# A change to a kernel

A Trainium2 kernel in raw Bass. Each change is traced through the code before it is run; then its result is given, and at the end why.

## The inputs

From the reference program:

~~~python
D_MODEL = 1024
BATCH = 1
SEQ = 128
DEPTH = 2
DEC_BATCH = 1
DEC_SEQ = 2048
PAST_LEN = 256
GRID_W = 64
N_MIXERS = 2
N_ATTN_LAYERS = (DEPTH + 1) // 2
N_MLSTM_LAYERS = DEPTH // 2
HEAD_DIM = 64
N_HEADS = D_MODEL // HEAD_DIM
N_KV_HEADS = N_HEADS // 4
GROUP = N_HEADS // N_KV_HEADS
WINDOW = 128
QBLK = 128
KWIN = QBLK + 2 * WINDOW
ROPE_BASE = 10000.0
ATTN_Q_DIM = N_HEADS * HEAD_DIM
ATTN_KV_DIM = N_KV_HEADS * HEAD_DIM
ATTN_IN_DIM = 2 * ATTN_Q_DIM + 2 * ATTN_KV_DIM
M_HEADS = 8
M_HD = D_MODEL // M_HEADS
M_DIM = M_HEADS * M_HD
M_CHUNK = 64
M_IN_DIM = 5 * M_DIM + 4 * M_HEADS
EPS = 1e-6
kernel_name = 'hybrid_dit_swa_mlstm_step'
_drawn_inputs = setup_inputs
def setup_inputs(seed: int = 0) -> dict:
    key = jax.random.key(seed)
    ks = jax.random.split(key, 24)
    def nrm(k, shape, s):
        return s * jax.random.normal(k, shape, dtype=jnp.float32)
    D = D_MODEL
    i_bias = nrm(ks[19], (N_MLSTM_LAYERS, 2, M_HEADS), 0.1)
    f_bias = 3.0 + nrm(ks[20], (N_MLSTM_LAYERS, 2, M_HEADS), 0.5)
    b_gates = jnp.stack([i_bias[:, 0], f_bias[:, 0], i_bias[:, 1], f_bias[:, 1]], axis=1).reshape(N_MLSTM_LAYERS, 4 * M_HEADS)
    return {
        'x_prompt': nrm(ks[0], (BATCH, SEQ, D), 1.0),
        'x_sample': nrm(ks[1], (DEC_BATCH, DEC_SEQ, D), 1.0),
        'cache_k': nrm(ks[2], (DEC_BATCH, N_ATTN_LAYERS, PAST_LEN, N_KV_HEADS, HEAD_DIM), 1.0),
        'cache_v': nrm(ks[3], (DEC_BATCH, N_ATTN_LAYERS, PAST_LEN, N_KV_HEADS, HEAD_DIM), 1.0),
        'state_C': nrm(ks[4], (DEC_BATCH, N_MLSTM_LAYERS, 2, M_HEADS, M_HD, M_HD), 0.5),
        'state_n': nrm(ks[5], (DEC_BATCH, N_MLSTM_LAYERS, 2, M_HEADS, M_HD), 0.5),
        'state_m': nrm(ks[6], (DEC_BATCH, N_MLSTM_LAYERS, 2, M_HEADS), 0.5),
        'c': nrm(ks[7], (DEC_BATCH, D), 1.0),
        'c_ctx': nrm(ks[8], (D,), 1.0),
        'attn_norm_w': 1.0 + nrm(ks[9], (N_ATTN_LAYERS, D), 0.02),
        'attn_ada_w': nrm(ks[10], (N_ATTN_LAYERS, D, 3 * D), 0.5 * D ** -0.5),
        'attn_ada_b': nrm(ks[11], (N_ATTN_LAYERS, 3 * D), 0.02),
        'attn_w_in': nrm(ks[12], (N_ATTN_LAYERS, D, ATTN_IN_DIM), D ** -0.5),
        'attn_sink': nrm(ks[13], (N_ATTN_LAYERS, N_HEADS), 0.5),
        'attn_w_out': nrm(ks[14], (N_ATTN_LAYERS, ATTN_Q_DIM, D), ATTN_Q_DIM ** -0.5),
        'mlstm_norm_w': 1.0 + nrm(ks[15], (N_MLSTM_LAYERS, D), 0.02),
        'mlstm_ada_w': nrm(ks[16], (N_MLSTM_LAYERS, D, 3 * D), 0.5 * D ** -0.5),
        'mlstm_ada_b': nrm(ks[17], (N_MLSTM_LAYERS, 3 * D), 0.02),
        'mlstm_w_in': nrm(ks[18], (N_MLSTM_LAYERS, D, M_IN_DIM), D ** -0.5),
        'mlstm_b_gates': b_gates,
        'mlstm_w_out': nrm(ks[21], (N_MLSTM_LAYERS, M_DIM, D), M_DIM ** -0.5),
        'final_norm_w': 1.0 + nrm(ks[22], (D,), 0.02),
    }
def setup_inputs(seed=0):
    import zlib
    import numpy as np
    out = dict(_drawn_inputs(seed))
    spreads = {}
    factors = {'state_m': 11.548,
     'attn_norm_w': 2.898,
     'attn_sink': 64.0,
     'final_norm_w': 21.443,
     'cache_k': 8.0,
     'cache_v': 8.0,
     'state_C': 3.294,
     'state_n': 3.922}
    for name, (base, spread) in spreads.items():
        noise = np.random.default_rng([zlib.crc32(name.encode()), seed]).standard_normal(out[name].shape)
        drawn = base * np.exp(spread * noise) if base else spread * noise
        out[name] = __import__('jax').numpy.asarray(drawn.astype(out[name].dtype))
    for name, factor in factors.items():
        out[name] = (out[name] * factor).astype(out[name].dtype)
    return out
~~~

## The kernel

This version passes the check below. Parts that the changes do not touch are left out, as marked.

~~~python
from contextlib import ExitStack
import concourse.bass as bass
from concourse import mybir
F32 = mybir.dt.float32
F32R = mybir.dt.float32r
BF16 = mybir.dt.bfloat16
ALU = mybir.AluOpType
ACT = mybir.ActivationFunctionType
AX = mybir.AxisListType
ds = bass.ds
P = 128
D = 1024
KT = D // P
SAMPLE = 2048
NS = SAMPLE // P
CTX = NS
NT = NS + 1
T = NT * P
PAST = 256
HD = 64
# ... lines 21 to 27 left out
NG = len(GROUPS)
KPAD = PAST
KLAT = KPAD + P
KREQ = KLAT + SAMPLE + P
KCOLS = KREQ + P
VT_LAT = KLAT // P
VT_REQ = KREQ // P
VTILES = KCOLS // P
# ... lines 36 to 51 left out
def at(n):
    return n + 1
def settle(E, eng):
    eng.sem_inc(E.s_tick, 1)
class NormTranspose:
    def __init__(self, E, ctx, layer, src, src_ready):
        nc = E.nc
        self.E, self.layer, self.src, self.src_ready = E, layer, src, src_ready
        sb = lambda n, s, d=F32: ctx.enter_context(nc.sbuf_tensor(f"{n}{layer}", s, d))
        sem = lambda n: E.semaphore(f"{n}{layer}")
# ... lines 62 to 75 left out
        self.bank = [E.bank[4:6], E.bank[6:8]]
# ... lines 77 to 82 left out
    def act_stats(self, eng, n, j):
        self.src_ready(eng, n, j)
        eng.wait_ge(self.s_tp, free(n))
        eng.activation(self.xn[j][:, :], self.src[j][:, :], ACT.Square,
                       accum_out=self.ss[:, j:j + 1]).then_inc(self.s_sq, 1)
        eng.wait_ge(self.s_sq, over(n))
        eng.wait_ge(self.s_rs, free(n))
        eng.activation(self.std[:, j:j + 1], self.ss[:, j:j + 1], ACT.Sqrt,
                       bias=self.E.eps[:, 0:1], scale=1.0 / D).then_inc(self.s_std, 1)
# ... lines 92 to 100 left out
    def pe_transpose(self, eng, n, j):
# ... lines 102 to 104 left out
        for k in range(KT):
            out = self.bank[j][k // 4][:, (k % 4) * P:(k % 4 + 1) * P]
            last = eng.transpose(out, self.xn[j][:, k * P:(k + 1) * P], self.E.ident[:, :])
        last.then_inc(self.s_tp, 1)
    def act_modulate(self, eng, n, j, cond):
        E, l = self.E, self.layer
        eng.wait_ge(self.s_tp, over(n))
        eng.wait_ge(self.s_lo, free(n))
        for k in range(4):
            last = eng.activation(self.htmp[j][:, k, :], self.bank[j][0][:, k * P:(k + 1) * P],
                                  ACT.Identity, bias=E.hshift[:, l, cond, k:k + 1],
                                  scale=E.hscale[:, l, cond, k:k + 1])
        last.then_inc(self.s_ha, 1)
    def dve_modulate(self, eng, n, j, cond):
        E, l = self.E, self.layer
        eng.wait_ge(self.s_tp, over(n))
        for k in range(4, KT):
            last = eng.tensor_scalar(self.htmp[j][:, k, :], self.bank[j][1][:, (k - 4) * P:(k - 3) * P],
# ... lines 123 to 134 left out
def phase_pre(E):
    nc = E.nc
    with ExitStack() as ctx:
        sb = lambda n, s, d=F32: ctx.enter_context(nc.sbuf_tensor(n, s, d))
        sem = lambda n: E.semaphore(n)
# ... lines 140 to 166 left out
        with nc.Block() as block:
# ... lines 168 to 305 left out
            def _(pe):
                pe.sem_inc(N.s_tp, 2)
                pe.wait_ge(s_const, 96)
                pe.transpose(vecps[:, 0:48], vecrows[:, :], E.ident[0:48, 0:48]).then_inc(s_vec, 1)
                pe.wait_ge(s_ck, 64)
                for t in range(2):
                    for h in range(NKV):
                        ins = pe.transpose(E.bank[4 + t][:, h * P:(h + 1) * P],
                                           ckr[:, t, h, :, :].rearrange("p r d -> p (r d)"), E.ident[:, :])
                    ins.then_inc(s_ckt, 1)
                pe.wait_ge(s_silu, 7)
                def turn(n):
                    layer, c = n // 6, n % 6
                    pe.wait_ge(s_row, n + 1)
                    if layer == 1:
                        pe.wait_ge(s_mod, 1)
                    for b in range(4):
                        at0 = ((c % 2) * 4 + b) * 33
                        ins = pe.transpose(modps[c // 2][:, at0:at0 + 33], mod_rows[c % 2][:, b * P:(b + 1) * P],
                                           E.ident[0:33, 0:33])
                    ins.then_inc(s_turned, 1)
                for n in range(12):
# ... lines 328 to 335 left out
                    if 1 <= c <= 4:
                        turn(n - 1)
                pe.wait_ge(s_ckc, 1)
                pair_loop(pe, lambda n, j, i, last: N.pe_transpose(pe, n, j))
class Projection:
    def __init__(self, E, ctx, tag, blocks_per_iter):
        nc = E.nc
        self.E, self.B = E, blocks_per_iter
        sb = lambda n, s, d=F32: ctx.enter_context(nc.sbuf_tensor(f"{tag}_{n}", s, d))
        sem = lambda n: E.semaphore(f"{tag}_{n}")
# ... lines 346 to 353 left out
    def sp_load(self, sp, n, pieces):
        sp.wait_ge(self.s_lo, at(n * 2))
        settle(self.E, sp)
        for c0, src in pieces:
            w = src.shape[-1]
            sp.dma_start(self.raw[:, :, c0:c0 + w], src).then_inc(self.s_raw, 16)
    def pool_hi(self, pool, n, loads):
        pool.wait_ge(self.s_raw, at(loads * 16))
        for half in range(2):
# ... lines 363 to 366 left out
            settle(self.E, pool)
            k = slice(4 * half, 4 * half + 4)
            pool.tensor_copy(self.hi[:, k, :], self.raw[:, k, :]).then_inc(self.s_hi, 1)
    def act_hi(self, act, n, loads):
        act.wait_ge(self.s_raw, at(loads * 16))
        for half in range(2):
# ... lines 373 to 376 left out
            k = slice(4 * half, 4 * half + 4)
            act.copy(self.hi[:, k, :], self.raw[:, k, :]).then_inc(self.s_hi, 1)
    def dve_lo(self, dve, n):
        for half in range(2):
            dve.wait_ge(self.s_hi, at(n * 2 + half + 1))
            k = slice(4 * half, 4 * half + 4)
            dve.tensor_tensor(self.lo[:, k, :], self.raw[:, k, :], self.hi[:, k, :],
                              ALU.subtract).then_inc(self.s_lo, 1)
    def pe_unit(self, pe, n, g, bank):
        E = self.E
        t0, t1 = GROUPS[g]
        tok = slice(t0 * P, t1 * P)
# ... lines 389 to 398 left out
def phase_attn(E):
    nc = E.nc
    SWAP = [(p + 16) % 32 for p in range(32)]
    with ExitStack() as ctx:
# ... lines 403 to 416 stand in the diff
        negm = sb("negm", [P, 2, 2])
        rsum = sb("rsum", [P, 2, 2])
# ... lines 419 to 425 stand in the diff
        (s_shuf, s_cos, s_rope, s_gth, s_release, s_kdup, s_vT, s_vS, s_kvo, s_kvst, s_ckl, s_cvl,
         s_const, s_pad, s_sin) = (sem(x) for x in (
# ... lines 428 to 438 stand in the diff
        ROPES = 3 * NG
        def kv_columns(kv):
            return [(0, w_in[:, :, ds(kv * HD + 2 * D, HD)]), (HD, w_in[:, :, ds(kv * HD + (2 * D + NKV * HD), HD)])]
# ... lines 442 to 447 stand in the diff
            return t0 * P, lat * P, (t1 - t0) * P - lat * P
        E.start_at_one()
        with nc.Block() as block:
            @block.sync
            def _(sp):
                sp.dma_start(sink[:, :], E.a["attn_sink"].partition_broadcast(P)).then_inc(s_const, 16)
                J.sp_load(sp, 0, kv_columns(0))
                def head(kv, last):
                    rope = 0
                    def load_weights(m):
                        col = (0 if kinds[m] == "q" else D) + (m - 1) // 2 * P
                        J.sp_load(sp, kv * 5 + m, [(0, w_in[:, :, ds(kv * (2 * P) + col, P)])])
                    for m, kind in enumerate(kinds):
                        if m < 4:
                            load_weights(m + 1)
                        if kind == "kv":
                            sp.wait_ge(s_S, at(kv * (2 * NU)))
                            settle(E, sp)
                            with nc.allow_non_contiguous_dma(reason="rows of one head"):
# ... lines 467 to 474 stand in the diff
                                b = rope % 2
                                if rope >= 2:
                                    sp.wait_ge(s_rope, at(kv * ROPES + rope - 1))
                                else:
# ... lines 479 to 481 left out
                        if kind == "kv":
                            sp.wait_ge(s_kvo, at(kv * 2 + 2))
                            settle(E, sp)
                            with nc.allow_non_contiguous_dma(reason="rows of one head"):
                                sp.dma_start(E.new_k[:, ds(kv * HD, HD)], kvout[:, 0, :]).then_inc(s_kvst, 16)
                                sp.dma_start(E.new_v[:, ds(kv * HD, HD)], kvout[:, 1, :]).then_inc(s_kvst, 16)
                        if kind == "g":
                            sub = m // 2 - 1
                            if sub == 1 and not last:
                                J.sp_load(sp, kv * 5 + 5, kv_columns(kv + 1))
                            sp.wait_ge(s_og, at(kv * (2 * NT) + (sub + 1) * NT))
                            sp.dma_start(E.ogT_dram[ds(kv * 2 + sub, 1), :, :].rearrange("a p t -> (a p) t"), gT[:, :]).then_inc(s_ogst, 16)
                all_heads(sp, NKV, head)
                sp.wait_ge(s_ogst, at(16 * 2 * NKV))
                sp.wait_ge(s_kvst, at(32 * NKV))
            @block.gpsimd
# ... lines 498 to 505 stand in the diff
                    for m, kind in enumerate(kinds):
# ... lines 507 to 520 stand in the diff
                        rows, dst, off = (HD, kT, KLAT) if kind == "kv" else (P, qT, 0)
                        for g in range(NG):
                            t0, wl, wc = lat_ctx(g)
                            b = rope % 2
                            if g == NG - 1:
# ... lines 526 to 528 left out
                            prod = pool.tensor_tensor(shuf[b][0:rows, 0:wl], shuf[b][0:rows, 0:wl],
                                                      cs[b][0:rows, 1, 0:wl], ALU.mult)
                            prod.then_inc(s_sin, 1)
                            pool.wait_ge(s_sin, at(kv * ROPES + rope + 1))
                            o = dst[0:rows, off + t0:off + t0 + wl]
                            pool.tensor_tensor(o, o, shuf[b][0:rows, 0:wl], ALU.add).then_inc(s_rope, 1)
# ... lines 535 to 537 left out
            def _(act):
                act.wait_ge(s_const, at(16))
                act.mul(nsink[:, :], sink[:, :], -1.0).then_inc(s_const, 1)
                with act.Fori(0, NKV) as kv:
                    for g in range(NG):
# ... lines 543 to 546 left out
                        ins = act.copy(kT[HD:P, KLAT + t0:KLAT + t0 + wl], kT[0:HD, KLAT + t0:KLAT + t0 + wl])
                        if wc:
                            act.copy(kT[HD:P, KREQ:KREQ + P], kT[0:HD, KREQ:KREQ + P]).then_inc(s_kdup, 1)
                        else:
                            ins.then_inc(s_kdup, 1)
                    act.wait_ge(s_pv, at(kv * (2 * NT)))
                    for r, (a, z) in enumerate(VGROUPS):
# ... lines 554 to 564 stand in the diff
                    act.copy(kvout[:, 0, :], E.bank[7][:, 0:HD]).then_inc(s_kvo, 1)
                    act.copy(kvout[:, 1, :], E.bank[6][:, 0:HD]).then_inc(s_kvo, 1)
                    for sub in range(2):
                        for g in range(NG):
                            t0, t1 = GROUPS[g]
# ... lines 570 to 572 left out
                            act.wait_ge(J.s_unit, at(kv * (5 * NG) + u + 1))
                            act.wait_ge(s_release, at(kv * (5 * NG) + u - 1))
                            act.activation(gth[e][:, 0:w], E.bank[u % 4][:, 0:w], ACT.Tanh, scale=0.5).then_inc(s_gth, 1)
                        base = kv * (2 * NU) + sub * NU
                        bbase = kv * (2 * NT) + sub * NT
# ... lines 578 to 607 stand in the diff
                def rope_unit(kv, rope, u, rows, dst, off, req, g):
                    t0, wl, wc = lat_ctx(g)
                    b = rope % 2
                    bank = E.bank[u % 4]
                    dve.wait_ge(J.s_unit, at(kv * (5 * NG) + u + 1))
                    dve.wait_ge(s_rope, at(kv * ROPES + (rope - 1 if rope >= 2 else 0)))
                    settle(E, dve)
                    dve.stream_shuffle(shuf[b][0:rows, 0:wl], bank[0:rows, 0:wl], SWAP).then_inc(s_shuf, 1)
                    dve.wait_ge(s_cs[b], at(kv * (16 * (8 - b)) + 16 * (rope // 2 + 1)))
                    ins = dve.tensor_tensor(dst[0:rows, off + t0:off + t0 + wl], bank[0:rows, 0:wl],
                                            cs[b][0:rows, 0, 0:wl], ALU.mult)
                    ins.then_inc(s_cos, 1)
                    if wc:
                        ins = dve.tensor_copy(dst[0:rows, req:req + P], bank[0:rows, wl:wl + P])
                    return ins
                J.dve_lo(dve, 0)
                def head(kv, last):
                    rope = 0
                    for m, kind in enumerate(kinds):
                        for g in range(NG):
# ... lines 628 to 630 left out
                            tok = slice(t0 * P, t1 * P)
                            if g == NG - 1 and m < 4:
                                J.dve_lo(dve, kv * 5 + m + 1)
                            if kind == "kv":
                                if g == 0:
                                    dve.wait_ge(s_ogst, at(kv * 32))
                                    dve.wait_ge(s_S, at(kv * (2 * NU)))
                                rope_unit(kv, rope, u, HD, kT, KLAT, KREQ, g)
                                dve.tensor_copy(gT[HD:P, tok], E.bank[u % 4][HD:P, 0:w]).then_inc(s_release, 1)
                                rope += 1
                            elif kind == "q":
                                if g == 0 and m == 3:
                                    dve.wait_ge(s_S, at(kv * (2 * NU) + NU))
                                ins = rope_unit(kv, rope, u, P, qT, 0, CTX * P, g)
                                if lat_ctx(g)[2]:
                                    ins.then_inc(s_release, 1)
                                else:
                                    dve.wait_ge(s_cos, at(kv * ROPES + rope + 1))
                                    dve.sem_inc(s_release, 1)
                                rope += 1
                            else:
# ... lines 652 to 654 left out
                                if g == 0 and m == 4:
                                    dve.wait_ge(s_ogst, at(kv * 32 + 16))
                                dve.wait_ge(s_gth, at(kv * (2 * NG) + (m // 2 - 1) * NG + g + 1))
                                dve.scalar_tensor_tensor(gT[:, tok], gth[e][:, 0:w], 1.0, E.bank[u % 4][:, 0:w],
                                                         ALU.add, ALU.mult).then_inc(s_release, 1)
# ... lines 660 to 662 left out
                        base = kv * (2 * NU) + sub * NU
                        bbase = kv * (2 * NT) + sub * NT
                        def softmax_max(w):
                            b, hh = w // 2, w % 2
                            head = kv * 4 + (2 * sub + hh)
                            dve.wait_ge(s_S, at(base + w + 1))
                            dve.tensor_reduce(mx[:, w % 2:w % 2 + 1], scores_of(w), AX.X, ALU.max).then_inc(s_mx, 1)
                            dve.wait_ge(s_mx, at(base + w + 1))
                            dve.wait_ge(s_p, at(base + (2 * b - 2 if b >= 2 else 0)))
                            dve.wait_ge(s_sarg, at(bbase + (b - 1 if b >= 2 else 0)))
                            dve.tensor_scalar(negm[:, b % 2, hh:hh + 1], mx[:, w % 2:w % 2 + 1], -(HD ** -0.5),
                                              nsink[:, ds(head, 1)], ALU.mult, ALU.min).then_inc(s_nm, 1)
                            if hh == 1:
                                dve.wait_ge(s_nm, at(base + w + 1))
# ... lines 677 to 715 stand in the diff
            def _(pe):
                pe.wait_ge(s_pad, at(4))
                with pe.Fori(0, NKV) as kv:
                    for m, kind in enumerate(kinds):
                        for g in range(NG):
# ... lines 721 to 723 left out
                            if u < 4 and m == 0:
                                pe.wait_ge(s_p, at(kv * (2 * NU)))
                            if m == 3:
                                pe.wait_ge(s_p, at(kv * (2 * NU) + NU))
                            J.pe_unit(pe, kv * 5 + m, g, E.bank[u % 4])
# ... lines 729 to 736 stand in the diff
                                    ins = pe.transpose(E.bank[4 + r][:, (t - a) * HD:(t - a + 1) * HD],
                                                       gT[HD:P, t * P:(t + 1) * P], E.ident[HD:P, HD:P])
                                ins.then_inc(s_vT, 1)
                            pe.wait_ge(s_kdup, at(kv * NG + NG))
                            pe.transpose(E.bank[7][:, 0:P], kT[:, KREQ:KREQ + P], E.ident[:, :]).then_inc(s_vT, 1)
# ... lines 742 to 744 left out
                        base = kv * (2 * NU) + sub * NU
                        bbase = kv * (2 * NT) + sub * NT
                        pe.wait_ge(s_rope, at(kv * ROPES + NG * (2 + sub)))
                        pe.wait_ge(s_release, at(kv * (5 * NG) + NG * (m + 1)))
                        if sub == 0:
                            pe.wait_ge(s_kdup, at(kv * NG + NG))
# ... lines 751 to 800 stand in the diff
    with ExitStack() as ctx:
        sb = lambda n, s, d=F32: ctx.enter_context(nc.sbuf_tensor(f"{n}_out{layer}", s, d))
        sem = lambda n: E.semaphore(f"{n}_out{layer}")
        w = sb("w", [P, KT, D])
        og = [sb(f"og{j}", [P, KT, P]) for j in range(2)]
# ... lines 806 to 811 left out
        s_og = [sem(f"og_loaded{j}") for j in range(2)]
# ... lines 813 to 830 left out
        def split_hi(act, n, j, i):
            act.wait_ge(s_og[j], i * 16 + 16)
            act.wait_ge(s_y, free(n))
            act.copy(og_hi[j][:, :, :], og[j][:, :, :]).then_inc(s_oghi, 1)
# ... lines 835 to 839 left out
        with nc.Block() as block:
            @block.sync
            def _(sp):
# ... lines 843 to 845 left out
                for s in s_st:
                    sp.sem_inc(s, 1)
                def tile(n, j, i, last):
                    sp.wait_ge(s_oglo if last_layer else s_y, free(n))
                    settle(E, sp)
                    with nc.allow_non_contiguous_dma(reason="512-byte rows"):
                        sp.dma_start(og[j][:, :, :], E.ogT_dram[:, :, ds(n * P, P)].rearrange("k p t -> p k t")).then_inc(s_og[j], 16)
                    sp.wait_ge(x_read, free(n))
                    settle(E, sp)
                    sp.wait_ge(s_st[j], i * 16 + 1)
                    settle(E, sp)
                    if last_layer:
                        src = E.x1_dram[ds(n * P, P), :]
                    else:
                        src = E.a["x_prompt"][0] if last else E.x_tile(n)
                    sp.dma_start(xb[j][:, :], src).then_inc(s_x[j], 16)
                    if last:
# ... lines 863 to 868 left out
            def _(pool):
                pool.sem_inc(s_x1, 2)
                if not last_layer:
                    pool.sem_inc(N.s_hi, 2)
                def tile(n, j, i, last):
# ... lines 874 to 880 left out
            def _(act):
                for half in range(2):
                    k = slice(4 * half, 4 * half + 4)
                    act.dma_start(w[:, k, :], w_out.rearrange("(k p) m -> p k m", p=P)[:, k, :]).then_inc(s_w[half], 16)
                if last_layer:
                    for s in (s_sq, s_std, s_oghi):
                        act.sem_inc(s, 2)
                    for k in range(KT):
                        if k % 4 == 0:
                            act.wait_ge(s_w[k // 4], 16)
                        act.copy(w_hi[:, k, :], w[:, k, :]).then_inc(s_whi, 1)
# ... lines 892 to 895 left out
                def tile(n, j, i, last):
# ... lines 897 to 899 left out
                    if not last_layer:
                        act.dma_start(E.x1_dram[ds(n * P, P), :], xb[j][:, :]).then_inc(s_st[j], 16)
# ... lines 902 to 909 left out
                    act.activation(std[:, j:j + 1], ss[:, j:j + 1], ACT.Sqrt, bias=E.eps[:, 0:1],
                                   scale=1.0 / D).then_inc(s_std, 1)
# ... lines 912 to 987 left out
ROWS = 64
# ... lines 989 to 991 left out
def phase_gates(E):
    nc = E.nc
    with ExitStack() as ctx:
        sb = lambda n, s, d=F32: ctx.enter_context(nc.sbuf_tensor(f"gt_{n}", s, d))
        sem = lambda n: E.semaphore(f"gt_{n}")
        raw, w_hi, w_lo = sb("w", [P, KT, P]), sb("w_hi", [P, KT, P], F32R), sb("w_lo", [P, KT, P], F32R)
        bias = sb("bias", [P, 1])
# ... lines 999 to 1006 left out
        with nc.Block() as block:
            @block.sync
            def _(sp):
                sp.dma_start(E.causal[:, :, :], E.a["causal_mask"]).then_inc(s_m0, 16)
                sp.wait_ge(s_zero, 4)
                with nc.allow_non_contiguous_dma(reason="gate columns and short vectors"):
# ... lines 1013 to 1023 left out
                    rows = E.rows_dram.rearrange("h c q t -> q h c t")
# ... lines 1025 to 1069 left out
            def _(act):
                act.wait_ge(s_w, 128)
                for g, (t0, t1) in enumerate(GROUPS):
# ... lines 1073 to 1075 left out
                    act.activation(nat4[:, 0:(t1 - t0) * P], E.bank[g][:, 0:(t1 - t0) * P], ACT.Identity,
                                   bias=bias[:, 0:1]).then_inc(s_nat, 1)
# ... lines 1078 to 1092 left out
            def _(dve):
# ... lines 1094 to 1145 left out
                for q in range(3):
                    dve.wait_ge(s_tr, q + 1)
                    for x in range(3):
                        n = min(8, NT - 8 * x)
                        src = E.bank[(3 * q + x) % 8][:, 0:n * ROWS].rearrange("p (c d y) -> p c d y", d=2, y=32)
                        ins = dve.tensor_copy(E.cols[:, 8 * x:8 * x + n, q, :, :], src[:, :, :, 0:MH])
                    ins.then_inc(s_col, 1)
def phase_mlstm(E):
# ... lines 1154 to 1156 left out
    with ExitStack() as ctx:
        sb = lambda n, s, d=F32: ctx.enter_context(nc.sbuf_tensor(f"m_{n}", s, d))
        sem = lambda n: E.semaphore(f"m_{n}")
        kT, qT, gT = sb("kT", [P, T]), sb("qT", [P, T]), sb("gT", [P, T])
# ... lines 1161 to 1168 left out
        den = [sb(f"den{j}", [P, 2]) for j in range(2)]
# ... lines 1170 to 1179 left out
        (s_E, s_qw, s_W, s_S, s_P, s_num, s_den, s_rec, s_part, s_hm, s_hT, s_og, s_ogst) = (sem(x) for x in (
            "exponent", "q_weighted", "weights", "scores", "products", "num_done", "den", "recip", "part",
            "h_ready", "h_turned", "gated", "stored"))
# ... lines 1183 to 1185 left out
        NU = 5 * NG
# ... lines 1187 to 1192 left out
        with nc.Block() as block:
# ... lines 1194 to 1245 left out
            def _(act):
                with act.Fori(0, MH) as h:
                    def evac(u):
# ... lines 1249 to 1251 left out
                        src = E.bank[u % 4][:, 0:w]
# ... lines 1253 to 1294 left out
                    for s in range(NT + 1):
# ... lines 1296 to 1300 left out
                        if c >= 0:
                            act.wait_ge(s_rec, at(h * NT + c + 1))
                            act.wait_ge(s_hm, at(h * NT + max(c - 1, 0)))
                            act.activation(part[c % 2][:, :], num_bank(c)[:, 0:MHD], ACT.Copy,
                                           scale=rec[c % 2][:, 0:1]).then_inc(s_part, 1)
# ... lines 1306 to 1456 left out
def build(nc, a, outs):
    E = Env()
    E.nc, E.a = nc, a
    (E.out_prompt, E.out_sample, new_k, new_v, E.new_C, E.new_n, E.new_m) = outs
    E.out_prompt = E.out_prompt[0]
    E.out_sample = E.out_sample[0]
    E.new_k = new_k[0, 0].rearrange("s h d -> s (h d)")
    E.new_v = new_v[0, 0].rearrange("s h d -> s (h d)")
    E.cache_v = a["cache_v"][0, 0].rearrange("(t p) h d -> p t (h d)", p=P)
    E.x_tile = lambda n: a["x_sample"][0, ds(n * P, P), :] if not isinstance(n, int) else a["x_sample"][0, n * P:(n + 1) * P, :]
    dram = lambda n, s: nc.dram_tensor(n, s, F32, kind="Internal").ap()
    E.gates_dram = dram("gate_rows", [2, 2, D])
    E.ckt_dram = dram("cached_keys_turned", [P, NKV * PAST])
    E.ogT_dram = dram("gated_output", [KT, P, T])
    E.x1_dram = dram("layer0_output", [T, D])
    E.rows_dram = dram("gate_rows_mlstm", [MH, NT, 4, P])
    E.decay_dram = dram("decays", [2, MH, NT])
    with ExitStack() as ctx:
        sb = lambda n, s, d=F32: ctx.enter_context(nc.sbuf_tensor(n, s, d))
        E.s_tick = ctx.enter_context(nc.semaphore("tick"))
# ... lines 1477 to 1480 left out
        E.semaphore = semaphore
# ... lines 1482 to 1485 left out
        E.start_at_one = start_at_one
# ... lines 1487 to 1491 left out
        E.PS = ctx.enter_context(nc.psum_tensor("psum", [P, 8, 512], F32))
        E.bank = [E.PS[:, b, :] for b in range(8)]
        E.ident = sb("ident", [P, P])
        E.eps = sb("eps", [P, 1])
        E.one = sb("one", [P, 1])
        E.hscale = sb("hscale", [P, 2, 2, KT])
        E.hshift = sb("hshift", [P, 2, 2, KT])
        with ExitStack() as c1:
            E.h_hi = c1.enter_context(nc.sbuf_tensor("h_hi", [P, KT, T], F32R))
            E.h_lo = c1.enter_context(nc.sbuf_tensor("h_lo", [P, KT, T], F32R))
            with ExitStack() as c2:
                E.wmask = c2.enter_context(nc.sbuf_tensor("wmask", [P, 3, 3 * P], BF16))
                E.identb = c2.enter_context(nc.sbuf_tensor("identb", [P, P], BF16))
# ... lines 1505 to 1553 left out
~~~

## The check

Each version is built for the chip and then run in the instruction-level simulator with its race detector on. The run must end, and the outputs must be finite and agree with the reference within bounds. A version can fail by a data race, a semaphore race, a deadlock, NaN or inf, wrong values, a read of memory that it has not written, or a refusal by the build. The simulator fills memory that was never written with NaN and refuses most reads of bytes that still belong to an earlier tile.

## Change 1, to the kernel above

~~~diff
--- before.py
+++ after.py
@@ -403,14 +403,14 @@
         sb = lambda n, s, d=F32: ctx.enter_context(nc.sbuf_tensor(n, s, d))
         sem = lambda n: E.semaphore(n)
         kT = sb("kT", [P, KCOLS])
-        vS = sb("vS", [P, VTILES, 2, HD])
+        vS = sb("vS", [P, VTILES, HD])
         qT = sb("qT", [P, T])
         gT = sb("gT", [P, T])
         cs = [sb(f"cs{b}", [P, 2, 512]) for b in range(2)]
         shuf = [sb(f"shuf{b}", [P, 512]) for b in range(2)]
         prob = [sb(f"prob{b}", [P, 640]) for b in range(4)]
         gth = prob[0:2]
-        probT = [sb(f"probT{b}", [P, 5, 2, P]) for b in range(2)]
+        probT = [sb(f"probT{b}", [P, 2, 5, P]) for b in range(2)]
         sink = sb("sink", [P, NHEAD])
         nsink = sb("nsink", [P, NHEAD])
         mx = sb("mx", [P, 2])
@@ -419,7 +419,7 @@
         sarg = sb("sarg", [P, 2, 2])
         esink = sb("esink", [P, 2, 2])
         den = sb("den", [P, 2, 2])
-        rden = sb("rden", [P, 2, 2])
+        rden = sb("rden", [P, 2, 2, HD])
         kvout = sb("kvout", [P, 2, HD])
         J = Projection(E, ctx, "attn", 5)
         s_cs = [sem(f"rotary_loaded{b}") for b in range(2)]
@@ -428,11 +428,10 @@
             "shuffled", "times_cos", "rotated", "gate_tanh", "proj_bank_free", "k_doubled",
             "v_turned", "v_stored", "kv_out_ready", "kv_out_stored", "cached_k_loaded", "cached_v_loaded",
             "sink_loaded", "pads_zero", "times_sin"))
-        s_pTc2 = sem("probsT_last_ready")
-        (s_S, s_mx, s_nm, s_p, s_pn, s_pT, s_pTc, s_pv, s_sarg, s_es, s_den, s_rd, s_og, s_ogst) = (
-            sem(x) for x in ("scores", "row_max", "neg_max", "probs", "probs_normalised", "probs_turned",
-                             "probsT_ready", "pv_done", "sink_minus_max", "sink_exp", "denominator", "recip_den",
-                             "o_gated", "o_stored"))
+        (s_S, s_mx, s_nm, s_p, s_pT, s_pTA, s_pTB, s_pv, s_sarg, s_es, s_den, s_rd, s_gr, s_og, s_ogst) = (
+            sem(x) for x in ("scores", "row_max", "neg_max", "probs", "probs_turned", "probsT_first_ready",
+                             "probsT_second_ready", "pv_done", "sink_minus_max", "sink_exp", "denominator", "recip_den",
+                             "gate_over_den", "o_gated", "o_stored"))
         w_in = E.a["attn_w_in"][0].rearrange("(k p) m -> p k m", p=P)
         NU = 2 * NT
         kinds = ["kv", "q", "g", "q", "g"]
@@ -442,6 +441,7 @@
         def scores_of(w):
             pair = E.PS[:, 2 * (w % 2):2 * (w % 2) + 2, :].rearrange("p a n -> p (a n)")
             return pair[:, 256:896] if w // 2 < CTX else pair[:, 512:512 + P]
+        weighted, spread = E.bank[6][:, 0:P], E.bank[6][:, P:2 * P]
         def lat_ctx(g):
             t0, t1 = GROUPS[g]
             lat = min(t1, NS) - t0
@@ -467,8 +467,7 @@
                                 sp.dma_start(kT[:, 0:PAST], E.ckt_dram[:, ds(kv * PAST, PAST)]).then_inc(s_ckl, 16)
                                 sp.wait_ge(s_pv, at(kv * (2 * NT)))
                                 settle(E, sp)
-                                for copy in range(2):
-                                    sp.dma_start(vS[:, 0:2, copy, :], E.cache_v[:, :, ds(kv * HD, HD)]).then_inc(s_cvl, 16)
+                                sp.dma_start(vS[:, 0:2, :], E.cache_v[:, :, ds(kv * HD, HD)]).then_inc(s_cvl, 16)
                         if kind != "g":
                             for g in range(NG):
                                 t0, wl, wc = lat_ctx(g)
@@ -498,8 +497,8 @@
             def _(pool):
                 pool.memset(kT[:, KPAD:KPAD + P], 0.0).then_inc(s_pad, 1)
                 pool.memset(kT[:, KREQ - P:KREQ], 0.0).then_inc(s_pad, 1)
-                pool.memset(vS[:, KPAD // P, :, :], 0.0).then_inc(s_pad, 1)
-                pool.memset(vS[:, KREQ // P - 1, :, :], 0.0).then_inc(s_pad, 1)
+                pool.memset(vS[:, KPAD // P, :], 0.0).then_inc(s_pad, 1)
+                pool.memset(vS[:, KREQ // P - 1, :], 0.0).then_inc(s_pad, 1)
                 J.pool_hi(pool, 0, 2)
                 def head(kv, last):
                     rope = 0
@@ -507,14 +506,6 @@
                         if kind == "g":
                             if m < 4:
                                 J.pool_hi(pool, kv * 5 + m + 1, kv * 6 + m + 3)
-                            base = kv * (2 * NU) + (m // 2 - 1) * NU
-                            bbase = kv * (2 * NT) + (m // 2 - 1) * NT
-                            for w in range(NU):
-                                b, hh = w // 2, w % 2
-                                pool.wait_ge(s_rd, at(bbase + b + 1))
-                                settle(E, pool)
-                                x = prob[w % 4][:, 0:(640 if b < CTX else P)]
-                                pool.tensor_scalar(x, x, rden[:, b % 2, hh:hh + 1], None, ALU.mult).then_inc(s_pn, 1)
                             if m == 4 and not last:
                                 J.pool_hi(pool, kv * 5 + 5, kv * 6 + 8)
                             continue
@@ -554,11 +545,10 @@
                         act.wait_ge(s_vT, at(kv * 4 + r + 1))
                         n_lat = min(z, NS) - a
                         src = E.bank[4 + r][:, 0:(z - a) * HD].rearrange("p (t d) -> p t d", d=HD)
-                        twice = lambda x, n: x.unsqueeze(2).to_broadcast([P, n, 2, HD])
                         if n_lat:
-                            ins = act.copy(vS[:, VT_LAT + a:VT_LAT + a + n_lat, :, :], twice(src[:, 0:n_lat, :], n_lat))
+                            ins = act.copy(vS[:, VT_LAT + a:VT_LAT + a + n_lat, :], src[:, 0:n_lat, :])
                         if z > NS:
-                            ins = act.copy(vS[:, VT_REQ:VT_REQ + 1, :, :], twice(src[:, CTX - a:CTX - a + 1, :], 1))
+                            ins = act.copy(vS[:, VT_REQ:VT_REQ + 1, :], src[:, CTX - a:CTX - a + 1, :])
                         ins.then_inc(s_vS, 1)
                     act.wait_ge(s_kvst, at(kv * 32))
                     act.wait_ge(s_vT, at(kv * 4 + 4))
@@ -578,30 +568,30 @@
                         def sink_exp(b):
                             act.wait_ge(s_sarg, at(bbase + b + 1))
                             act.activation(esink[:, b % 2, :], sarg[:, b % 2, :], ACT.Exp).then_inc(s_es, 1)
-                        def pT_copy(w):
-                            b, hh = w // 2, w % 2
-                            act.wait_ge(s_pT, at(base + w + 1))
+                        def turned_second(b):
+                            act.wait_ge(s_pT, at(base + 2 * b + 2))
+                            act.wait_ge(s_pv, at(bbase + (b - 1 if b >= 2 else 0)))
+                            n = 4 if b < CTX else 1
+                            ins = act.copy(probT[b % 2][:, 1, 0:n, :],
+                                           E.bank[5][:, 0:n * P].rearrange("p (t q) -> p t q", t=n))
                             if b < CTX:
-                                act.wait_ge(s_pv, at(bbase + (b - 1 if b >= 2 else 0)))
-                                act.copy(probT[b % 2][:, 3:5, hh, :],
-                                         E.bank[5][:, 0:2 * P].rearrange("p (t q) -> p t q", t=2)).then_inc(s_pTc2, 1)
-                            else:
-                                act.sem_inc(s_pTc2, 1)
-                        for s in range(NU + 3):
-                            if s < NU:
-                                w = s
-                                b, hh = w // 2, w % 2
-                                act.wait_ge(s_nm, at(base + w + 1))
-                                act.wait_ge(s_pT, at(base + (w - 3 if w >= 4 else 0)))
-                                act.wait_ge(s_den, at(bbase + (b - 1 if b >= 2 else 0)))
-                                n = 640 if b < CTX else P
-                                act.activation(prob[w % 4][:, 0:n], scores_of(w), ACT.Exp,
-                                               bias=negm[:, b % 2, hh:hh + 1], scale=HD ** -0.5,
-                                               accum_out=rsum[:, b % 2, hh:hh + 1]).then_inc(s_p, 1)
-                                if hh == 1:
-                                    sink_exp(b)
-                            if s >= 3:
-                                pT_copy(s - 3)
+                                ins = act.copy(probT[b % 2][:, :, 4, :],
+                                               E.bank[7][:, 0:2 * P].rearrange("p (h q) -> p h q", h=2))
+                            ins.then_inc(s_pTB, 1)
+                        for s in range(NT + 1):
+                            if s < NT:
+                                b, n = s, 640 if s < CTX else P
+                                for hh in range(2):
+                                    w = 2 * b + hh
+                                    act.wait_ge(s_nm, at(base + w + 1))
+                                    act.wait_ge(s_pT, at(base + (w - 3 if w >= 4 else 0)))
+                                    act.wait_ge(s_den, at(bbase + (b - 1 if b >= 2 else 0)))
+                                    act.activation(prob[w % 4][:, 0:n], scores_of(w), ACT.Exp,
+                                                   bias=negm[:, b % 2, hh:hh + 1], scale=HD ** -0.5,
+                                                   accum_out=rsum[:, b % 2, hh:hh + 1]).then_inc(s_p, 1)
+                                sink_exp(b)
+                            if s >= 1:
+                                turned_second(s - 1)
             @block.vector
             def _(dve):
                 dve.wait_ge(s_const, at(17))
@@ -677,39 +667,37 @@
                                 dve.wait_ge(s_es, at(bbase + (b - 1 if b >= 2 else 0)))
                                 dve.tensor_tensor(sarg[:, b % 2, :], negm[:, b % 2, :],
                                                   sink[:, ds(kv * 4 + 2 * sub, 2)], ALU.add).then_inc(s_sarg, 1)
-                        def pT_copy(w):
-                            b, hh = w // 2, w % 2
-                            dve.wait_ge(s_pT, at(base + w + 1))
+                        def turned_first(b):
+                            dve.wait_ge(s_pT, at(base + 2 * b + 1))
                             dve.wait_ge(s_pv, at(bbase + (b - 1 if b >= 2 else 0)))
-                            n = 3 if b < CTX else 1
-                            dve.tensor_copy(probT[b % 2][:, 0:n, hh, :],
-                                            E.bank[4][:, 0:n * P].rearrange("p (t q) -> p t q", t=n)).then_inc(s_pTc, 1)
+                            n = 4 if b < CTX else 1
+                            dve.tensor_copy(probT[b % 2][:, 0, 0:n, :],
+                                            E.bank[4][:, 0:n * P].rearrange("p (t q) -> p t q", t=n)).then_inc(s_pTA, 1)
                         def denominators(b):
                             p = b % 2
                             dve.wait_ge(s_p, at(base + 2 * b + 2))
                             dve.wait_ge(s_es, at(bbase + b + 1))
                             dve.tensor_tensor(den[:, p, :], rsum[:, p, :], esink[:, p, :], ALU.add).then_inc(s_den, 1)
                             dve.wait_ge(s_den, at(bbase + b + 1))
-                            dve.wait_ge(s_pn, at(base + (2 * b - 2 if b >= 2 else 0)))
-                            dve.reciprocal(rden[:, p, :], den[:, p, :]).then_inc(s_rd, 1)
+                            dve.wait_ge(s_pv, at(bbase + (b - 1 if b >= 2 else 0)))
+                            dve.reciprocal(rden[:, p, :, :], den[:, p, :].unsqueeze(2).to_broadcast([P, 2, HD])).then_inc(s_rd, 1)
                         def gate(b):
+                            g = gT[:, b * P:(b + 1) * P]
                             dve.wait_ge(s_pv, at(bbase + b + 1))
-                            for hh in range(2):
-                                g = gT[HD * hh:HD * hh + HD, b * P:(b + 1) * P]
-                                ins = dve.scalar_tensor_tensor(
-                                    g, E.bank[6 + b % 2][HD * hh:HD * hh + HD, hh * P:(hh + 1) * P], 0.5, g,
-                                    ALU.mult, ALU.mult)
-                            ins.then_inc(s_og, 1)
-                        for s in range(NU + 5):
-                            if s < NU:
-                                softmax_max(s)
-                            if s >= 2 and s % 2 == 0 and (s - 2) // 2 < NT:
-                                denominators((s - 2) // 2)
-                            if 3 <= s < NU + 3:
-                                pT_copy(s - 3)
-                            if s >= 6 and s % 2 == 0:
-                                gate((s - 6) // 2)
-                            if s == NU + 3 and m == 4 and not last:
+                            dve.scalar_tensor_tensor(g, spread, 0.5, g, ALU.mult, ALU.mult).then_inc(s_gr, 1)
+                            dve.wait_ge(s_gr, at(bbase + b + 1))
+                            dve.tensor_tensor(g, weighted, g, ALU.mult).then_inc(s_og, 1)
+                        for s in range(NT + 2):
+                            if 1 <= s < NT + 1:
+                                denominators(s - 1)
+                            if s < NT:
+                                softmax_max(2 * s)
+                                softmax_max(2 * s + 1)
+                            if 1 <= s < NT + 1:
+                                turned_first(s - 1)
+                            if s >= 2:
+                                gate(s - 2)
+                            if s == NT and m == 4 and not last:
                                 J.dve_lo(dve, kv * 5 + 5)
                 all_heads(dve, NKV, head)
             @block.tensor
@@ -729,8 +717,8 @@
                         if kind == "kv":
                             pe.wait_ge(s_release, at(kv * (5 * NG) + NG))
                             pe.wait_ge(s_og, at(kv * (2 * NT)))
-                            pe.wait_ge(s_pTc, at(kv * (2 * NU)))
-                            pe.wait_ge(s_pTc2, at(kv * (2 * NU)))
+                            pe.wait_ge(s_pTA, at(kv * (2 * NT)))
+                            pe.wait_ge(s_pTB, at(kv * (2 * NT)))
                             settle(E, pe)
                             for r, (a, z) in enumerate(VGROUPS):
                                 for t in range(a, z):
@@ -751,50 +739,55 @@
                             pe.wait_ge(s_vS, at(kv * 3 + 3))
                             pe.wait_ge(s_kvo, at(kv * 2 + 2))
                             pe.wait_ge(s_ckl, at(kv * 16 + 16))
-                            pe.wait_ge(s_cvl, at(kv * 32 + 32))
-                        def scores(w):
-                            b, hh = w // 2, w % 2
-                            if w >= 2:
-                                pe.wait_ge(s_p, at(base + w - 1))
-                            r = slice(HD * hh, HD * hh + HD)
-                            q = qT[r, b * P:(b + 1) * P]
-                            s0, s1 = E.bank[2 * (w % 2)], E.bank[2 * (w % 2) + 1]
+                            pe.wait_ge(s_cvl, at(kv * 16 + 16))
+                        def scores(b):
+                            if b >= 1:
+                                pe.wait_ge(s_p, at(base + 2 * b))
+                            rows = [slice(HD * hh, HD * hh + HD) for hh in range(2)]
+                            q = [qT[r, b * P:(b + 1) * P] for r in rows]
                             if b == CTX:
-                                pe.matmul(s1[:, 0:P], q, kT[r, KREQ:KREQ + P], start=True, stop=True).then_inc(s_S, 1)
+                                for hh, r in enumerate(rows):
+                                    pe.matmul(E.bank[2 * hh + 1][:, 0:P], q[hh], kT[r, KREQ:KREQ + P],
+                                              start=True, stop=True).then_inc(s_S, 1)
                                 return
                             mask = 0 if b == 0 else 2 if b == NS - 1 else 1
                             k0 = KLAT + (b - 1) * P
-                            pe.matmul(s0[:, 256:512], q, kT[r, 0:PAST], start=True, stop=True)
-                            pe.matmul(s1[:, 0:3 * P], q, kT[r, k0:k0 + 3 * P], start=True, stop=False)
-                            pe.matmul(s1[:, 0:3 * P], E.identb[:, :], E.wmask[:, mask, :], start=False,
-                                      stop=True).then_inc(s_S, 1)
-                        def turn(w):
-                            b = w // 2
-                            pe.wait_ge(s_pn, at(base + w + 1))
-                            if w >= 1:
-                                pe.wait_ge(s_pTc, at(base + w))
-                                pe.wait_ge(s_pTc2, at(base + w))
-                            for t in range(5 if b < CTX else 1):
-                                out = E.bank[4 + t // 3][:, (t % 3) * P:(t % 3 + 1) * P]
-                                ins = pe.transpose(out, prob[w % 4][:, t * P:(t + 1) * P], E.ident[:, :])
-                            ins.then_inc(s_pT, 1)
+                            for hh, r in enumerate(rows):
+                                pe.matmul(E.bank[2 * hh][:, 256:512], q[hh], kT[r, 0:PAST], start=True, stop=True)
+                            for hh, r in enumerate(rows):
+                                pe.matmul(E.bank[2 * hh + 1][:, 0:3 * P], q[hh], kT[r, k0:k0 + 3 * P], start=True, stop=False)
+                            for hh in range(2):
+                                pe.matmul(E.bank[2 * hh + 1][:, 0:3 * P], E.identb[:, :], E.wmask[:, mask, :], start=False,
+                                          stop=True).then_inc(s_S, 1)
+                        def turn(b):
+                            pe.wait_ge(s_pTA, at(bbase + b))
+                            pe.wait_ge(s_pTB, at(bbase + b))
+                            for hh in range(2):
+                                w = 2 * b + hh
+                                pe.wait_ge(s_p, at(base + w + 1))
+                                for t in range(5 if b < CTX else 1):
+                                    out = E.bank[4 + hh][:, t * P:(t + 1) * P] if t < 4 else E.bank[7][:, hh * P:(hh + 1) * P]
+                                    ins = pe.transpose(out, prob[w % 4][:, t * P:(t + 1) * P], E.ident[:, :])
+                                ins.then_inc(s_pT, 1)
                         def pv(b):
-                            pe.wait_ge(s_pTc, at(base + 2 * b + 2))
-                            pe.wait_ge(s_pTc2, at(base + 2 * b + 2))
-                            pe.wait_ge(s_og, at(bbase + (b - 1 if b >= 2 else 0)))
+                            pe.wait_ge(s_pTA, at(bbase + b + 1))
+                            pe.wait_ge(s_pTB, at(bbase + b + 1))
+                            pe.wait_ge(s_rd, at(bbase + b + 1))
+                            pe.wait_ge(s_og, at(bbase + b))
                             tiles = [0, 1] + [VT_LAT + b + x for x in (-1, 0, 1)] if b < CTX else [VT_REQ]
                             for t, v in enumerate(tiles):
-                                ins = pe.matmul(E.bank[6 + b % 2][:, 0:2 * P], vS[:, v, :, :].rearrange("p a d -> p (a d)"),
-                                                probT[b % 2][:, t, :, :].rearrange("p h q -> p (h q)"),
-                                                start=(t == 0), stop=(t == len(tiles) - 1))
-                            ins.then_inc(s_pv, 1)
-                        for s in range(NU + 4):
-                            if s < NU:
+                                for hh in range(2):
+                                    pe.matmul(weighted[HD * hh:HD * hh + HD, :], vS[:, v, :], probT[b % 2][:, hh, t, :],
+                                              start=(t == 0), stop=(t == len(tiles) - 1))
+                            pe.transpose(spread, rden[:, b % 2, :, :].rearrange("p h d -> p (h d)"),
+                                         E.ident[:, :]).then_inc(s_pv, 1)
+                        for s in range(NT + 2):
+                            if s < NT:
                                 scores(s)
-                            if s >= 5 and s % 2 == 1:
-                                pv((s - 5) // 2)
-                            if 3 <= s < NU + 3:
-                                turn(s - 3)
+                            if 1 <= s < NT + 1:
+                                turn(s - 1)
+                            if s >= 2:
+                                pv(s - 2)
 def phase_out(E, layer):
     nc = E.nc
     last_layer = layer == 1
~~~

### Trace

1. Hunks in order.
- `vS` becomes [P, VTILES, HD]; `probT` becomes [P, 2, 5, P]; `rden` becomes [P, 2, 2, HD].
- Semaphores: `s_pn`, `s_pTc`, `s_pTc2` go; `s_pTA`, `s_pTB`, `s_gr` come.
- `weighted` = bank 6 columns 0:128, `spread` = bank 6 columns 128:256.
- SP: one cache_v DMA per head on `s_cvl`.
- Pool: `vS` memsets reshaped; the normalise loop removed.
- ACT: single `vS` copies; `turned_second` reads banks 5 and 7; loop over NT+1.
- DVE: `turned_first` reads bank 4; broadcast reciprocal; two-step `gate`; loop over NT+2.
- PE: entry waits, `s_cvl` 16 per head, `scores`, `turn`, `pv` per block.

2. Counts. NT = 17, NU = 34. Per sub, `s_S`, `s_p`, `s_pT`, `s_nm` rise by 34, matching `base`. `s_pTA`, `s_pTB`, `s_pv`, `s_rd`, `s_gr`, `s_og`, `s_den` rise by 17, matching `bbase`; at b = 16 `turned_second` puts its increment on the bank 5 copy. The entry waits `at(kv * (2 * NT))` equal 34 per head. `s_cvl` gets one DMA, 16, per head, and the PE waits for `kv * 16 + 16`. The body of `start_at_one` is left out.

3. Deadlock? Orders by step s: PE scores(s), turn(s-1), pv(s-2). ACT exp(2s), exp(2s+1), sink_exp(s), turned_second(s-1). DVE denominators(s-1), max(2s), max(2s+1), turned_first(s-1), gate(s-2).
- s=0: scores(0) free; DVE max 0, 1; ACT exps, sink_exp(0).
- s=1: scores(1) needs `s_p` 2, met. turn(0) needs pTA, pTB 0. denominators(0) needs `s_es` 1, met. ACT exps 2, 3, then turned_second(0) needs `s_pT` 2, met.
- s=2: scores(2) needs `s_p` 4. turn(1) needs pTA, pTB 1, from step 1. pv(0) needs `s_rd` 1, `s_og` 0. exp(4) needs `s_pT` 1, `s_den` 1.
- s=3: denominators(2) waits `s_pv` 1: pv(0), PE step 2, whose needs come from step 1. turn(2) needs pTB 2, ACT step 2. pv(1) needs `s_og` 1: gate(0), DVE step 2.
- s=17: turn(16), pv(15); s=18: pv(16) needs `s_og` 16, gate(15) at DVE step 17; gate(16) closes.
Each wait points to an earlier step or an earlier item of the same step; no cycle.

4. Score banks 0 to 3. scores(b) writes them only after `s_p` 2b, so both exps of block b-1 are complete, and each exp waited on `s_nm`, which follows the reduce. Do readers meet writers in one bank? Head 0 is released by the mask matmul into bank 1; afterwards only bank 3 is written, and head 0 reads banks 0 and 1. The two row tiles (partitions 0:64, 64:128) write different banks. The full-row mask matmul adds into a bank that a 64-row matmul began; the Trainium skill, "TensorE: Matmul & The Clock Gate", states that matmuls start and end in program order. Closed.

5. Removed Pool loop. Its waits were `s_rd` before and `s_pn` after. `turn` now waits `s_p` w+1 directly. `prob[w % 4]` reuse: exp(w) waits `s_pT` w-3, the end of the transposes of w-4. `rden` reuse: reciprocal(b) waits `s_pv` b-1, carried by the transpose of pv(b-2) that reads it. `gth` aliases `prob[0:2]`: the tanh of sub 1 follows turned_second(16) on ACT, which waited `s_pT` 34. The Pool's `J.pool_hi` for the next head now comes earlier; its guards at lines 363 to 366 are left out, while line `pool.wait_ge(self.s_raw, ...)` still orders it after the load.

6. Banks 4, 5, 7. turn(b) waits pTA b and pTB b, so the copies of block b-1 are done; pTB sits on the bank 7 copy, the later of two ACT instructions in a strict FIFO queue. DVE reads bank 4 after `s_pT` 2b+1, while the PE writes banks 5 and 7 for hh=1: no shared bank. ACT reads 5 and 7 after `s_pT` 2b+2, when both halves of bank 7 are written. Only ACT reads bank 7. At head entry, the K transpose into bank 7 follows the wait on pTB; `s_kvo` kv*2+2 precedes the first turn. Ordered.

7. `probT[b % 2]`. DVE writes [0, 0:4]; ACT writes [1, 0:4] and [:, 4]: disjoint, together all ten tiles that pv reads. At b = 16 only [hh, 0] is written and read. Both writers wait `s_pv` b-1, the end of pv(b-2). pv waits both pTA and pTB b+1.

8. Bank 6, now single. pv(b) waits `s_og` b, so gate(b-1) has finished both reads; `s_og` is on the second one, which waited `s_gr`. gate(b) waits `s_pv` b+1, on the last PE instruction of pv. For sub 1, `bbase` = 17 covers gate(16) of sub 0. At head entry the wait on `s_og` precedes any PE write. Race closed.

9. Two interleaved groups in bank 6, both `start=(t == 0)`. Does the second start wipe the first? The Trainium skill, "PSUM — Partial Sum Buffer", says the zero region is the bank times the quadrants written, and groups in different quadrants are independent. hh=0 writes partitions 0:64, hh=1 64:128. Both use all 128 rows, so they are column tiles, which may share a bank. The transpose into `spread` clears bits, not data, after the last accumulation; the next t=0 matmul starts afresh. The bits hold.

10. Values. `weighted`[hh*64+d, q] = sum over keys of v[k, d]·p[q, k], unnormalised, p ≤ 1 since `negm` = min(-max/8, -sink). `rden`[q, hh, d] = 1/den[q, hh]; its transpose gives `spread`[hh*64+d, q]. gate gives g·0.5·spread·weighted, the earlier product. den ≥ about 1, since either the top score or the sink term is exp(0), so the reciprocal is finite. `rden` is fully written per parity before pv reads it (`s_rd` b+1).

11. Operands. Each gate instruction has one PSUM input and one SBUF input, all from partition 0, fp32, output in place over the same bytes; the read after write on `g` is fenced by `s_gr`. The reciprocal input is a step-0 free dimension with dim 0 the partition; it waits `s_den` b+1. Whether the reciprocal builder takes a broadcast input, the Trainium skill does not say; the access pattern itself is legal. The matmul output at partition 64 is a legal column position, M = 64, N = 128. SBUF shrinks: `vS` drops 21·256 bytes, `rden` adds 1008.

12. DVE neighbours. softmax_max(2s+1) follows max(2s): `mx` columns differ; `mx` column reuse at w+2 follows the wait on `s_nm` at hh=1, which covers both `tensor_scalar` reads. `negm` and `sarg` waits are for block b-2 and still met. `rsum` rewrite waits `s_den` b-1; `esink` rewrite in sink_exp(b) follows that same wait on ACT. `den` rewrite at denominators(b) versus reciprocal(b-2): gate(b-2) comes later than denominators(b)? At step b+1 denominators(b) follows gate(b-2) of step b, which waited pv(b-2), itself after `s_rd` b-1. Closed.

13. Weighing. No fault follows from the printed lines. The riskiest new access is the single bank 6, holding two accumulation groups and the transposed reciprocals while DVE reads it; `pe.wait_ge(s_og, at(bbase + b))` and the `s_pv` increment on the transpose close it. The residual risk is the builder's or simulator's handling of the interleaved groups and the broadcast reciprocal. The forecast is a pass.

Verdict before the run: it passes the check (chance of passing: 77 in 100).

### Result

The version passed the check. It also gave the right result on a Trainium2 chip.

## Why change 1 passed

A near version failed with a data race:

~~~text
PsumBankConflict: PSUM bank conflict (core 0): Activation READ(psum) and the earlier PE WRITE(psum) both use PSUM bank 7, partitions 0-31, and nothing orders them: the earlier instruction is PE instruction #674 and engine Activation is only synchronized with PE instructions through #673.
Prior Instruction I-5389 :  PE Matmult wait:S[gate_over_den]>=R[PE_tmp_5014] out=[dt.float32@psum_set+3840:[[4096, 128], [1, 128]]] in=[dt.float32@ident_set:[[128, 128], [1, 128]], dt.float32@rden_set:[[256, 128], [1, 128]]] start_tensor_calc=True stop_tensor_calc=True is_transpose=True tile_size=(128, 128) tile_position=(0, 0)  update:S[recip_spread]++1
[cut]
~~~

From that version to this one (the hunks that bear on the fault; 2 others are left out):

~~~diff
--- before.py
+++ after.py
@@ -442,8 +442,5 @@
             pair = E.PS[:, 2 * (w % 2):2 * (w % 2) + 2, :].rearrange("p a n -> p (a n)")
             return pair[:, 256:896] if w // 2 < CTX else pair[:, 512:512 + P]
-        def weighted(b):
-            return E.bank[6][:, (b % 4) * P:(b % 4 + 1) * P]
-        def spread(b):
-            return E.bank[7][:, (2 + b % 2) * P:(3 + b % 2) * P]
+        weighted, spread = E.bank[6][:, 0:P], E.bank[6][:, P:2 * P]
         def lat_ctx(g):
             t0, t1 = GROUPS[g]
@@ -774,18 +770,16 @@
                                     ins = pe.transpose(out, prob[w % 4][:, t * P:(t + 1) * P], E.ident[:, :])
                                 ins.then_inc(s_pT, 1)
-                            pe.wait_ge(s_rd, at(bbase + b + 1))
-                            pe.wait_ge(s_gr, at(bbase + (b - 1 if b >= 2 else 0)))
-                            pe.transpose(spread(b), rden[:, b % 2, :, :].rearrange("p h d -> p (h d)"),
-                                         E.ident[:, :]).then_inc(s_R, 1)
                         def pv(b):
                             pe.wait_ge(s_pTA, at(bbase + b + 1))
                             pe.wait_ge(s_pTB, at(bbase + b + 1))
-                            pe.wait_ge(s_og, at(bbase + (b - 3 if b >= 4 else 0)))
+                            pe.wait_ge(s_rd, at(bbase + b + 1))
+                            pe.wait_ge(s_og, at(bbase + b))
                             tiles = [0, 1] + [VT_LAT + b + x for x in (-1, 0, 1)] if b < CTX else [VT_REQ]
                             for t, v in enumerate(tiles):
                                 for hh in range(2):
-                                    ins = pe.matmul(weighted(b)[HD * hh:HD * hh + HD, :], vS[:, v, :], probT[b % 2][:, hh, t, :],
-                                                    start=(t == 0), stop=(t == len(tiles) - 1))
-                            ins.then_inc(s_pv, 1)
+                                    pe.matmul(weighted[HD * hh:HD * hh + HD, :], vS[:, v, :], probT[b % 2][:, hh, t, :],
+                                              start=(t == 0), stop=(t == len(tiles) - 1))
+                            pe.transpose(spread, rden[:, b % 2, :, :].rearrange("p h d -> p (h d)"),
+                                         E.ident[:, :]).then_inc(s_pv, 1)
                         for s in range(NT + 2):
                             if s < NT:
~~~

The easiest place to break is PSUM bank 7. ACT copies `E.bank[7][:, 0:2 * P]` after `act.wait_ge(s_pT, at(base + 2 * b + 2))`. That is safe only if the transpose carrying that increment is the PE's last write to bank 7 until `turn(b + 1)` passes its wait on `s_pTB`. Here it is, because `spread = E.bank[6][:, P:2 * P]` keeps the reciprocals out of bank 7.

The near version put `spread(b)` in bank 7 and transposed into it right after the `s_pT` increment. The message names that write: I-5389, input `rden_set`, output offset 3840 = 7·512 + 256, so columns 256:384. It is PE instruction #674, and ACT was synchronized only through #673. The instruction just before it is the transpose that carries `s_pT` 2b+2. In the printed ACT code, the read of bank 7 behind that wait is the copy in `turned_second`, columns 0:256.

The columns are disjoint, but the rule goes by bank. The Trainium skill, "PSUM — Partial Sum Buffer", states that two engines on one bank and quadrant collide even at different addresses, and the message agrees. The near version on a chip: not run.

In bank 6 the transpose is the last instruction of `pv` and carries `s_pv`, which `gate` awaits before both reads. `pe.wait_ge(s_og, at(bbase + b))` holds the next writes until both reads end.

The trace in hindsight. The forecast was right. Steps 6 and 8 decided it: step 6 ordered bank 7 by `s_pT` and `s_pTB`, step 8 ordered bank 6 by `s_pv` and `s_og`.

Step 13 ranked bank 6 riskiest; the near version's message names bank 7. Step 8 omitted ACT's read `E.bank[6][:, 0:HD]` into `kvout`, which `pe.wait_ge(s_kvo, at(kv * 2 + 2))` orders before `pv`. Step 2 rested on the unprinted `start_at_one`, step 5 on the unprinted guards in `pool_hi`.

The build, the check and the right result on the chip settle, for these inputs, the doubts of steps 11 and 13: the broadcast reciprocal and the two interleaved groups in bank 6.

To carry over. When a change places a new PE output in spare columns of a PSUM bank, list every engine that reads that bank. Check that what each reader awaits, directly or through another engine's wait, covers the PE's last write to the bank ahead of the read, not only the last write to its own columns.
